# A change to a kernel

A Trainium2 kernel in Tile for eight cores. Each change is traced through the code before it is run; then its result is given, and at the end why.

## The inputs

From the reference program:

~~~python
D_MODEL = 1024
BATCH = 1
SEQ = 256
DEPTH = 2
GRID_W = 64
CTX_LEN = 256
BLOCK_Q = 128
RET_CHUNK = 128
ROPE_THETA = 10000.0
EPS = 1e-6
RET_HEADS = 8
RET_HEAD_DIM = 64
GQA_HEADS = 8
GQA_KV_HEADS = 2
GQA_HEAD_DIM = 64
GQA_GROUP = GQA_HEADS // GQA_KV_HEADS
MLA_HEADS = 8
MLA_Q_RANK = 384
MLA_KV_RANK = 256
MLA_NOPE = 64
MLA_ROPE = 32
MLA_V = 64
FFN_DIM = 2816
N_EXPERTS = 8
TOP_K = 2
EXPERT_DIM = 3584
RET_W = RET_HEADS * RET_HEAD_DIM
GQA_QW = GQA_HEADS * GQA_HEAD_DIM
GQA_KW = GQA_KV_HEADS * GQA_HEAD_DIM
L0_WIDTHS = (RET_W, RET_W, RET_W, RET_W, GQA_QW, GQA_KW, GQA_KW)
L0_IN = sum(L0_WIDTHS)
L0_SPLITS = tuple(int(v) for v in np.cumsum(L0_WIDTHS)[:-1])
L1_WIDTHS = (MLA_Q_RANK, MLA_KV_RANK, MLA_ROPE)
L1_IN = sum(L1_WIDTHS)
L1_SPLITS = tuple(int(v) for v in np.cumsum(L1_WIDTHS)[:-1])
kernel_name = "hybrid_retention_gqa_mla_moe_dit"
~~~

The reference program's inputs, by name, type and shape, before any split over the cores:

~~~text
x: bfloat16 [1, 256, 1024]
c: bfloat16 [1, 1024]
ctx: bfloat16 [1, 256, 1024]
c_ctx: bfloat16 [1024]
l0_ada_w: bfloat16 [1024, 6144]
l0_ada_b: bfloat16 [6144]
l0_norm1_g: bfloat16 [1024]
l0_norm2_g: bfloat16 [1024]
l0_w_in: bfloat16 [1024, 2816]
l0_ret_log_decay: bfloat16 [2, 8]
l0_q_norm_g: bfloat16 [64]
l0_k_norm_g: bfloat16 [64]
l0_w_out: bfloat16 [1024, 1024]
l0_ffn_w1: bfloat16 [1024, 2816]
l0_ffn_w3: bfloat16 [1024, 2816]
l0_ffn_w2: bfloat16 [2816, 1024]
l1_ada_w: bfloat16 [1024, 6144]
l1_ada_b: bfloat16 [6144]
l1_norm1_g: bfloat16 [1024]
l1_norm2_g: bfloat16 [1024]
l1_w_in: bfloat16 [1024, 672]
l1_q_lora_g: bfloat16 [384]
l1_kv_lora_g: bfloat16 [256]
l1_w_uq: bfloat16 [384, 768]
l1_w_ukv: bfloat16 [256, 1024]
l1_q_nope_g: bfloat16 [64]
l1_q_rope_g: bfloat16 [32]
l1_k_nope_g: bfloat16 [64]
l1_k_rope_g: bfloat16 [32]
l1_w_out: bfloat16 [512, 1024]
l1_router: bfloat16 [1024, 8]
l1_exp_w1: bfloat16 [8, 1024, 3584]
l1_exp_w3: bfloat16 [8, 1024, 3584]
l1_exp_w2: bfloat16 [8, 3584, 1024]
~~~

## The kernel

This version passes the check below. Parts that the changes do not touch are left out, as marked.

~~~python
import numpy as np
import concourse.bass as bass
from concourse import mybir
BF = mybir.dt.bfloat16
F32 = mybir.dt.float32
ACT = mybir.ActivationFunctionType
ALU = mybir.AluOpType
AX = mybir.AxisListType
GROUPS = [list(range(8))]
EPS = 1e-6
NE = 8
AXES = ("core_a", "core_b", "hbm")
DBG = None
def input_shard_spec():
    a = AXES
    return {
        "x": (None, a, None),
        "ctx": (None, a, None),
        "c": (None, a),
        "c_ctx": (a,),
        "l0_ada_w": (a, None),
        "l1_ada_w": (a, None),
# ... lines 23 to 29 left out
def rope_tables(rot_dim):
    n = 256
    row = np.repeat(np.arange(4), 64).astype(np.float32)
    col = np.tile(np.arange(64), 4).astype(np.float32)
    ad = rot_dim // 2
    inv = (10000.0 ** (-np.arange(0, ad, 2, dtype=np.float32) / ad)).astype(np.float32)
    ang = np.concatenate([row[:, None] * inv, col[:, None] * inv], axis=-1)
    return (np.repeat(np.cos(ang), 2, axis=1).astype(np.float32),
            np.repeat(np.sin(ang), 2, axis=1).astype(np.float32))
def kernel(tc, ins, outs):
    nc = tc.nc
    V, S, G, T, SP = nc.vector, nc.scalar, nc.gpsimd, nc.tensor, nc.sync
# ... lines 42 to 47 left out
    ENG = [mybir.EngineType.PE, mybir.EngineType.Activation, mybir.EngineType.DVE]
    pid = SP.partition_id()
    with tc.sbuf_pool(name="sb", bufs=1) as P, \
         tc.psum_pool(name="ps", bufs=1) as PS, \
         tc.manual_schedule(engines={mybir.EngineType.SP}):
        END = {"cc": 0, "xtok": 0, "vst": 0, "lgst": 0, "ada0": 1, "ada1": 1, "wqk": 1, "wtk": 1, "lg": 1, "grow": 1, "tcb": 1, "tsb": 1,
# ... lines 54 to 62 left out
        CAP = 207 * 1024
        st = [0]
        placed = []
        ESTART = [3, 3, 3, 4, 5, 6, 7.1, 7.2]
        ESLOT = [0, 1, 2, 3, 4, 5, 0, 1]
        EBYTES = 7168 + 7168 + 8192
        for e in range(NE):
            placed.append((CAP - EBYTES * (ESLOT[e] + 1), EBYTES, ESTART[e], 7 + 0.1 * e))
        def sb(shape, dt, name, end=None):
            n = 2 if dt == BF else 4
            for x in shape[1:]:
                n *= x
            n = (n + 31) // 32 * 32
            a, b = st[0], END.get(name, 8) if end is None else end
            busy = sorted((o, m) for o, m, c, d in placed if c <= b and a <= d)
            if b <= 2:
                off = CAP - n
                for o, m in sorted(busy, key=lambda t: -(t[0] + t[1])):
                    if o < off + n and off < o + m:
                        off = o - n
                off = off // 32 * 32
            else:
                off = 0
                for o, m in busy:
                    if o < off + n and off < o + m:
                        off = o + m
            if not (0 <= off and off + n <= CAP): print("FAIL", name, n, a, b, [x for x in sorted(placed) if x[2] <= b and a <= x[3]])
            assert 0 <= off and off + n <= CAP, (name, off, n)
            placed.append((off, n, a, b))
            return P.tile(shape, dt, name=name, tag=name, offset=off)
        nt_ = [0]
        def tmp(shape, dt, name):
            nt_[0] += 1
            return sb(shape, dt, f"{name}_{nt_[0]}", end=st[0])
        bcount = [0]
        brange = [0, 8]
        def bank(dt=F32, at=None, n=1):
            if at is None:
                at = brange[0] + bcount[0] % (brange[1] - brange[0])
                bcount[0] += 1
            return PS.tile([128, n * (512 if dt == F32 else 1024)], dt, name=f"bank{at}", tag=f"bank{at}_{n}", offset=2048 * at)
        def dbg(name, ap):
            if DBG is not None:
                d = nc.dram_tensor("dbg_" + name, list(ap.shape), ap.dtype)
                nc.gpsimd.dma_start(out=d[:], in_=ap)
                DBG.append("dbg_" + name)
        def after(tile_elem, src_elem, eng=None):
            (eng or G).tensor_copy(tile_elem, src_elem)
        cc = sb([128, 2], BF, "cc")
        SP.dma_start(out=cc[:, 0:1], in_=ins["c"][0].unsqueeze(1))
        S.dma_start(out=cc[:, 1:2], in_=ins["c_ctx"][:].unsqueeze(1))
        ada0 = sb([128, 6144], BF, "ada0")
        SP.dma_start(out=ada0[:, 0:2048], in_=ins["l0_ada_w"][:, 0:2048])
        xtok = sb([64, 1024], BF, "xtok")
        SP.dma_start(out=xtok[0:32, :], in_=ins["x"][0])
        SP.dma_start(out=xtok[32:64, :], in_=ins["ctx"][0])
        lg = sb([128, 2], BF, "lg")
        for i in range(2):
            SP.dma_start(out=lg[:, i:i + 1],
                         in_=ins["l0_ret_log_decay"][i:i + 1, bass.ds(pid, 1)].broadcast_to([128, 1]))
        vst = sb([128, 128], BF, "vst")
        SP.dma_start(out=vst[0:48, :], in_=ins["l0_ada_b"].rearrange("(a p) -> a p", p=128))
        SP.dma_start(out=vst[48:96, :], in_=ins["l1_ada_b"].rearrange("(a p) -> a p", p=128))
# ... lines 126 to 128 left out
        SP.dma_start(out=lgst[0:3, :], in_=ins["l1_q_lora_g"].rearrange("(a p) -> a p", p=128))
        SP.dma_start(out=lgst[3:5, :], in_=ins["l1_kv_lora_g"].rearrange("(a p) -> a p", p=128))
# ... lines 131 to 139 left out
        def head_loads(dep):
# ... lines 141 to 145 left out
            SP.dma_start(out=wtk[:, :, 128:192], in_=win[:, :, bass.ds(pid * 64 + 2048, 64)])
            SP.dma_start(out=wtk[:, :, 192:256], in_=win[:, :, bass.ds(kvg * 64 + 2560, 64)])
            SP.dma_start(out=wtk[:, :, 256:320], in_=win[:, :, bass.ds(kvg * 64 + 2688, 64)])
            SP.dma_start(out=wtk[:, :, 0:64], in_=win[:, :, bass.ds(pid * 64 + 1024, 64)])
            SP.dma_start(out=wtk[:, :, 64:128], in_=win[:, :, bass.ds(pid * 64 + 1536, 64)])
            o = 0
            for k, n in (("l0_q_norm_g", 64), ("l0_k_norm_g", 64), ("l1_q_nope_g", 64), ("l1_k_nope_g", 64),
                         ("l1_q_rope_g", 32), ("l1_k_rope_g", 32)):
                SP.dma_start(out=grow[:, o:o + n], in_=ins[k][:].unsqueeze(0).broadcast_to([128, n]))
                goff[k] = o
                o += n
            SP.dma_start(out=tcb[:], in_=cosb[:].rearrange("(t p) n -> p t n", p=128))
            SP.dma_start(out=tsb[:], in_=sinb[:].rearrange("(t p) n -> p t n", p=128))
        idf = sb([128, 128], F32, "idf")
        G.memset(idf[:], 1.0)
        G.affine_select(out=idf[:], in_=idf[:], pattern=[[-1, 128]], compare_op=ALU.is_equal, fill=0.0,
                        base=0, channel_multiplier=1)
        ident = sb([128, 128], BF, "ident")
        V.tensor_copy(ident[:], idf[:])
        one1 = sb([128, 128], BF, "one1")
        V.memset(one1[:], 1.0)
        zer = sb([128, 512], BF, "zer")
        V.memset(zer[:], 0.0)
        triU = sb([128, 128], BF, "triU")
        G.affine_select(out=triU[:], in_=one1[:], pattern=[[1, 128]], compare_op=ALU.is_gt, fill=0.0, base=0, channel_multiplier=-1)
        triE = sb([8, 3, 8], BF, "triE")
        G.affine_select(out=triE[:, 0:2, :], in_=one1[0:8, 0:16].rearrange("p (a e) -> p a e", a=2), pattern=[[0, 2], [1, 8]],
                        compare_op=ALU.is_gt, fill=0.0, base=0, channel_multiplier=-1)
        G.affine_select(out=triE[:, 2, :], in_=one1[0:8, 0:8], pattern=[[1, 8]],
                        compare_op=ALU.is_equal, fill=0.0, base=0, channel_multiplier=-1)
        iot = sb([128, 512], mybir.dt.float16, "iot")
        G.iota(iot[:], pattern=[[1, 512]], base=1, channel_multiplier=0, allow_small_or_imprecise_dtypes=True)
        onesd = sb([128, 128], BF, "onesd")
        V.memset(onesd[:], 1.0 / 1024)
        I32 = mybir.dt.int32
        def rsqrt(dst, src):
            shp = list(src.shape)
            yi = tmp(shp, I32, "yi")
            V.tensor_scalar(yi[:], src.bitcast(I32), -0.5, float(0x5f375a86), op0=ALU.mult, op1=ALU.add)
            y = yi[:].bitcast(F32)
            t = tmp(shp, F32, "yt")
            for i in range(2):
                V.tensor_tensor(out=t[:], in0=y, in1=y, op=ALU.mult)
                V.scalar_tensor_tensor(t[:], t[:], -0.5, src, op0=ALU.mult, op1=ALU.mult)
                V.scalar_tensor_tensor(dst if i == 1 else y, t[:], 1.5, y, op0=ALU.add, op1=ALU.mult)
        ccf = sb([128, 2], F32, "ccf")
        V.tensor_copy(ccf[:], cc[:])
        cth = sb([128, 2], F32, "cth")
        S.activation(cth[:], ccf[:], ACT.Tanh, scale=0.5)
        ch = sb([128, 2], F32, "ch")
        V.tensor_scalar(ch[:], ccf[:], 0.5, None, op0=ALU.mult)
        scf = sb([128, 2], F32, "scf")
        V.scalar_tensor_tensor(scf[:], cth[:], 1.0, ch[:], op0=ALU.add, op1=ALU.mult)
        sc = sb([128, 2, 2], BF, "sc")
        V.tensor_copy(sc[:, 0, :], scf[:])
        V.tensor_tensor(out=sc[:, 1, :], in0=scf[:], in1=sc[:, 0, :], op=ALU.subtract)
        pv = bank(BF)
        T.transpose(pv[:, 0:128], vst[:], ident[:])
        vt = sb([128, 128], F32, "vt")
        V.tensor_copy(vt[:], pv[:, 0:128])
        pl = bank(BF)
        T.transpose(pl[:, 0:5], lgst[:], ident[0:5, 0:5])
        lgn = sb([128, 5], F32, "lgn")
        V.tensor_copy(lgn[:], pl[:, 0:5])
        def ada_part(rhs, psum, w, j0, j1):
            for j in range(j0, j1):
                T.matmul(psum[:, 4 * (j - j0):4 * (j - j0) + 4], lhsT=w[:, j * 128:(j + 1) * 128],
                         rhs=rhs[:].rearrange("p z t -> p (z t)"), start=True, stop=True)
        def allgather(dst, src, pattern):
            with tc.collective(replica_groups=GROUPS, shared_outs=[dst], sems=1) as cc_:
                (recv,) = cc_.sems
                n = cc_.remote_dma_broadcast_einops(dst, src, remote_sem=recv, repeat=pattern)
                cc_.wait_inc(recv, n, acquire=[dst])
        def alltoall(dst, src, pattern):
            with tc.collective(replica_groups=GROUPS, shared_outs=[dst], sems=1) as cc_:
                (recv,) = cc_.sems
                n = cc_.remote_dma_broadcast_einops(dst, src, remote_sem=recv, rearrange=pattern)
                cc_.wait_inc(recv, n, acquire=[dst])
        def warm_pe(n, src, at):
            wz = tmp([128, 128], BF, "wz")
            G.memset(wz[:], 0.0)
            after(wz[0:1, 0:1], src)
            pb = bank(at=at)
            for _ in range(n):
                T.matmul(pb[:], lhsT=wz[:], rhs=zer[:], start=True, stop=True)
        mod = [sb([128, 48, 2], F32, "mod0"), sb([128, 48, 2], F32, "mod1")]
        W = {}
        def weight_loads(dep):
# ... lines 234 to 255 left out
        def ada_exchange(parts, tag, rhs, fin=True):
# ... lines 257 to 268 left out
            if tag == "a":
                head_loads(pa[0:1, 0:1])
            allgather(pg[:], pa[:], "R p f -> S p R f")
            def finish():
                sm = sb([128, ncol], F32, "sm" + tag)
                V.tensor_reduce(sm[:], pg[:].rearrange("p r f -> p f r"), axis=AX.X, op=ALU.add)
                off = 0
                for (l, w, j0, j1) in parts:
                    n = j1 - j0
                    V.tensor_tensor(out=mod[l][:, j0:j1, :], in0=sm[:, off:off + 2 * n].rearrange("p (j t) -> p j t", t=2),
                                    in1=vt[:, 48 * l + j0:48 * l + j1].unsqueeze(2).broadcast_to([128, n, 2]), op=ALU.add)
                    off += 2 * n
            if not fin:
# ... lines 282 to 285 left out
        def mk_gain(l, i):
            j = 8 + 24 * i
            V.scalar_tensor_tensor(gsc[l][i][:], mod[l][:, j:j + 8, :], 1.0,
                                   vt[:, 96 + 16 * l + 8 * i:104 + 16 * l + 8 * i].unsqueeze(2).broadcast_to([128, 8, 2]),
                                   op0=ALU.add, op1=ALU.mult)
        mk_gain(0, 0)
        px = bank(BF)
        for k in range(8):
            T.transpose(px[:, k * 64:(k + 1) * 64], xtok[:, k * 128:(k + 1) * 128], ident[0:64, 0:64])
        xT = sb([128, 8, 64], F32, "xT")
        V.tensor_copy(xT[:], px[:, 0:512].rearrange("p (k t) -> p k t", t=64))
        def split(hi, lo, src):
            S.copy(hi, src)
            V.tensor_tensor(out=lo, in0=src, in1=hi, op=ALU.subtract)
        def norm_mod(dst, src, l, i, nt, tg, gain_first=True, pm=None):
            if pm is None:
                sq = tmp([128, 8, nt], BF, "sq" + tg)
                S.activation(sq[:], src, ACT.Square)
                pm = bank()
                for k in range(8):
                    T.matmul(pm[:, 0:nt], lhsT=onesd[:], rhs=sq[:, k, :], start=(k == 0), stop=(k == 7))
            ms = tmp([128, nt], F32, "ms" + tg)
            V.tensor_scalar(ms[:], pm[:, 0:nt], EPS, None, op0=ALU.add)
            r = tmp([128, nt], F32, "r" + tg)
            rsqrt(r[:], ms[:])
            xg = tmp([128, 8, nt], F32, "xg" + tg)
            s0 = mod[l][:, 24 * i:24 * i + 8, :]
            g0 = gsc[l][i][:]
            if nt == 64:
                v4 = lambda a: a.rearrange("p k (a t) -> p k a t", a=2)
                bc = lambda a: a.unsqueeze(3).broadcast_to([128, 8, 2, 32])
            else:
                v4 = lambda a: a
                bc = lambda a: a[:, :, 0:1].broadcast_to([128, 8, 32])
            rb = r[:].unsqueeze(1).broadcast_to([128, 8, nt])
            if gain_first:
                G.tensor_tensor(out=v4(xg[:]), in0=v4(src), in1=bc(g0), op=ALU.mult)
                V.tensor_tensor(out=xg[:], in0=xg[:], in1=rb, op=ALU.mult)
            else:
                V.tensor_tensor(out=xg[:], in0=src, in1=rb, op=ALU.mult)
                V.tensor_tensor(out=v4(xg[:]), in0=v4(xg[:]), in1=bc(g0), op=ALU.mult)
            V.tensor_tensor(out=v4(dst), in0=v4(xg[:]), in1=bc(s0), op=ALU.add)
        def residual(dst, psum, prev, gate, nt, sq, pm, k0, k1, kb=0):
            d, p, g = dst[:, k0:k1, :], psum[:, nt * (k0 - kb):nt * (k1 - kb)], gate[:, k0:k1]
            if nt == 64:
                V.tensor_tensor(out=d.rearrange("p k (a t) -> p k a t", a=2), in0=p.rearrange("p (k a t) -> p k a t", a=2, t=32), in1=g, op=ALU.mult)
            else:
                V.tensor_tensor(out=d, in0=p.rearrange("p (k t) -> p k t", t=nt), in1=g, op=ALU.mult)
            V.tensor_tensor(out=d, in0=d, in1=prev[:, k0:k1, :], op=ALU.add)
            S.activation(sq[:, k0:k1, :], d, ACT.Square)
            if pm is not None:
                for k in range(k0, k1):
                    T.matmul(pm[:, 0:nt], lhsT=onesd[:], rhs=sq[:, k, :], start=(k == 0), stop=(k == 7))
        hf = sb([128, 8, 64], F32, "hf")
        h1 = sb([128, 2, 8, 64], BF, "h1")
# ... lines 341 to 345 left out
        hA = sb([128, 2, 8, 2, 8, 32], BF, "hA")
        with tc.collective(replica_groups=GROUPS, shared_outs=[hA[:]], sems=4) as cc_:
            for a in range(2):
                for z in range(2):
                    n = cc_.remote_dma_broadcast_einops(hA[:, z, :, a], h1[:, z, :, 32 * a:32 * a + 32], remote_sem=cc_.sems[2 * z + a],
                                                        repeat="R p k t -> S p k R t")
            after(ada0[0:1, 2048:2049], h1[0:1, 1, 7, 63:64])
            SP.dma_start(out=ada0[:, 2048:6144], in_=ins["l0_ada_w"][:, 2048:6144])
            after(ada1[0:1, 0:1], h1[0:1, 1, 7, 63:64])
            SP.dma_start(out=ada1[:], in_=ins["l1_ada_w"][:])
            for a in range(2):
                for z in range(2):
                    cc_.wait_inc(cc_.sems[2 * z + a], n, acquire=[hA[:, z, :, a]])
        st[0] = 1
        sc2 = sb([128, 2, 2], BF, "sc2", end=1)
        def late_ada(dep):
            after(sc2[0:1, 0, 0:1], dep, V)
            V.tensor_copy(sc2[:], sc[:])
            return ada_exchange([(0, ada0, 16, 48)], "b", [sc2], fin=False)
# ... lines 365 to 384 left out
        V.tensor_tensor(out=dA[:], in0=dA[:], in1=t2[:], op=ALU.add)
# ... lines 386 to 388 left out
        V.tensor_tensor(out=dB[:], in0=t1[:], in1=t2[:], op=ALU.add)
# ... lines 390 to 401 left out
        def tok_lhs(hall, z, k, i):
            return hall[:, z, k].rearrange("p a r t -> p (a r t)")[:, 128 * i:128 * i + 128]
        ZK = [(z, k) for z in range(2) for k in range(8)]
# ... lines 405 to 417 left out
        def scale_rows(i0, i1):
            c = slice(2 * i0, 2 * i1)
            V.tensor_scalar(qs[:, c], qs[:, c], EPS, None, op0=ALU.add)
            rsqrt(qr[:, c], qs[:, c])
            V.tensor_tensor(out=aqk[:, i0:i1], in0=rp[:, i0:i1],
                            in1=qr[:, c].rearrange("p (i z) -> p i z", z=2).unsqueeze(3).broadcast_to([128, i1 - i0, 2, 64]), op=ALU.mult)
            for i in range(i0, i1):
                T.transpose(pq[:, i * 128:(i + 1) * 128], aqk[:, i].rearrange("p z d -> p (z d)"), idf[:])
            t = slice(128 * i0, 128 * i1)
            V.tensor_copy(aqT[:, t], pq[0:64, t])
            S.copy(akT[:, t], pq[64:128, t])
# ... lines 429 to 499 left out
        def gscore(i, at):
            lo, hi = lohi(i)
            w = 128 * (hi - lo)
            pS = bank(at=at)
            T.matmul(pS[:, 0:w], lhsT=aqT[:, 128 * i:128 * i + 128], rhs=akT[:, 128 * lo:128 * hi], start=True, stop=True)
            V.tensor_reduce(nms[:, i:i + 1], pS[:, 0:w], axis=AX.X, op=ALU.max, negate=True)
            S.activation(prob[:, i, 0:w], pS[:, 0:w], ACT.Exp, bias=nms[:, i:i + 1], accum_out=sums[:, i:i + 1])
        def rscore_c(m, at):
            pB = bank(at=at)
            T.matmul(pB[:], lhsT=rkT[:, 256 + 128 * m:384 + 128 * m], rhs=rqT[:], start=True, stop=True)
            V.tensor_tensor(out=sdc[:, m, 0:256], in0=pB[:, 0:256], in1=dB[:, m, :], op=ALU.mult)
            V.tensor_tensor(out=sdc[:, m, 256:512], in0=pB[:, 256:512], in1=dA[:, m, :], op=ALU.mult)
# ... lines 512 to 551 left out
            on = sb([128, 4, 64], F32, "on")
# ... lines 553 to 572 left out
        EW = []
        def load_expert(dep):
            e = len(EW)
            o = CAP - EBYTES * (ESLOT[e] + 1)
            w1 = P.tile([128, 8, 448], BF, name=f"ew1_{e}", tag=f"ew1_{e}", offset=o)
            w3 = P.tile([128, 8, 448], BF, name=f"ew3_{e}", tag=f"ew3_{e}", offset=o + 7168)
            w2 = P.tile([128, 4, 1024], BF, name=f"ew2_{e}", tag=f"ew2_{e}", offset=o + 14336)
            EW.append((w1, w3, w2))
            if dep is not None:
                after(w1[0:1, 0, 0:1], dep)
            SP.dma_start(out=w1[:], in_=ins["l1_exp_w1"][e].rearrange("(k p) n -> p k n", p=128))
            SP.dma_start(out=w3[:], in_=ins["l1_exp_w3"][e].rearrange("(k p) n -> p k n", p=128))
            SP.dma_start(out=w2[:, 0:3, :], in_=ins["l1_exp_w2"][e][0:384, :].rearrange("(k p) n -> p k n", p=128))
            SP.dma_start(out=w2[:, 3, :], in_=ins["l1_exp_w2"][e][320:448, :])
        st[0] = 2
        def gate_bc(l, j, nt):
            g = mod[l][:, 8 * j:8 * j + 8, :]
            if nt == 64:
                return g.unsqueeze(3).broadcast_to([128, 8, 2, 32])
            return g[:, :, 0:1].broadcast_to([128, 8, 32])
# ... lines 593 to 599 left out
        G.tensor_tensor(out=s2f[:, 1], in0=mod[0][:, 24:32, :], in1=s2f[:, 0], op=ALU.subtract)
        ps2 = bank(at=3)
        FT = ((0, 128), (128, 128), (256, 96))
# ... lines 603 to 661 left out
        with tc.collective(replica_groups=GROUPS, shared_outs=[h[:] for hh in hB for h in hh] + [rB[:]], sems=5) as cc_:
# ... lines 663 to 668 left out
            for u in range(2):
                for z in range(2):
                    cc_.wait_inc(cc_.sems[2 * u + z], n, acquire=[hB[u][z][:]])
            cc_.wait_inc(cc_.sems[4], n, acquire=[rB[:]])
        st[0] = 3
        for _ in range(3):
# ... lines 675 to 707 left out
        with tc.collective(replica_groups=GROUPS, shared_outs=[f[:] for f in fr], sems=4) as cc_:
            for p in range(4):
# ... lines 710 to 717 left out
                if p > 0:
                    cc_.wait_inc(cc_.sems[p - 1], n, acquire=[fr[p - 1][:]])
            cc_.wait_inc(cc_.sems[3], n, acquire=[fr[3][:]])
        sq2 = sb([128, 8, 64], BF, "sq2", end=4)
        xg2 = sb([128, 8, 64], F32, "xgl", end=4)
# ... lines 723 to 725 left out
        def piece_sum(p):
            pz = bank(at=p)
            for r in range(8):
                for z in range(2):
                    T.matmul(pz[:, 0:128], lhsT=ident[:], rhs=fr[p][:, r, z].rearrange("p k t -> p (k t)"),
                             start=(r == 0 and z == 0), stop=(r == 7 and z == 1))
            k = slice(2 * p, 2 * p + 2)
            gb = gsc[1][0][:, k, :].unsqueeze(3).broadcast_to([128, 2, 2, 32])
            residual(x2, pz, x1, gate_bc(0, 5, 64), 64, sq2, None, 2 * p, 2 * p + 2, 2 * p)
            V.tensor_tensor(out=v4(xg2[:, k]), in0=v4(x2[:, k]), in1=gb, op=ALU.mult)
            split(h3[:, 0, k, :], h3[:, 1, k, :], xg2[:, k])
        def piece_front(p):
            for k in (2 * p, 2 * p + 1):
                for z in range(2):
                    T.matmul(pl1[0:64, 0:384], lhsT=h3[:, z, k, :], rhs=wi1[:, k, 0:384], start=(k == 0 and z == 0), stop=(k == 7 and z == 1))
                    T.matmul(pl2[0:64, 0:288], lhsT=h3[:, z, k, :], rhs=wi1[:, k, 384:672], start=(k == 0 and z == 0), stop=(k == 7 and z == 1))
        with tc.manual_schedule(engines={mybir.EngineType.SP, mybir.EngineType.PE}):
            piece_sum(0)
            for p in range(1, 4):
# ... lines 745 to 747 left out
            for k in range(8):
                T.matmul(pm3[0:64, 0:1], lhsT=sq2[:, k, :], rhs=onesd[:, 0:1], start=(k == 0), stop=(k == 7))
            piece_front(3)
        ms3 = sb([64, 1], F32, "ms3", end=4)
# ... lines 752 to 759 left out
        SP.dma_start(out=wo1[:], in_=ins["l1_w_out"].rearrange("(r p) n -> p r n", p=128))
        with tc.manual_schedule(engines={mybir.EngineType.SP, mybir.EngineType.PE, mybir.EngineType.DVE, mybir.EngineType.Activation}):
            u3 = sb([64, 672], F32, "u3", end=4)
            V.scalar_tensor_tensor(u3[:, 0:384], pl1[0:64, 0:384], r3[:], sWb[:, 0:384], op0=ALU.mult, op1=ALU.add)
# ... lines 764 to 767 left out
            after(s4b[0:1, 0, 0:1], r3[0:1, 0:1])
            G.tensor_copy(s4b[:], mod[1][:, 24:32, 0:1].broadcast_to([128, 8, 32]))
            psr = bank(at=3)
            for k in range(8):
                T.matmul(psr[0:32, 0:8], lhsT=s4b[:, k, :], rhs=rtf[:, k, :], start=(k == 0), stop=(k == 7))
            ps4 = [bank(at=h) for h in range(2)]
            for k in range(8):
                T.transpose(ps4[k // 4][0:32, 128 * (k % 4):128 * (k % 4) + 128], s4b[:, k, :], idf[:])
            lss = sb([64, 3], F32, "lss")
            junk = sb([64, 384], BF, "junk")
# ... lines 778 to 801 left out
            for k in range(6):
                T.transpose(pt6[:, 64 * k:64 * k + 64], lat[:, 128 * k:128 * k + 128], idf[0:64, 0:64])
            latf = sb([128, 6, 64], F32, "latf")
            lq = sb([128, 2, 3, 32], BF, "lq", end=5)
            lkv = sb([128, 2, 2, 64], BF, "lkv", end=5)
            lkr = sb([96, 2, 64], BF, "lkr", end=5)
            gl = lambda k0, k1, n: lgn[:, k0:k1].unsqueeze(2).broadcast_to([128, k1 - k0, n])
            p3v = lambda k0, k1: pt6[:, 64 * k0:64 * k1].rearrange("p (k t) -> p k t", t=64)
            V.tensor_tensor(out=latf[:, 3:5, :], in0=p3v(3, 5), in1=gl(3, 5, 64), op=ALU.mult)
# ... lines 811 to 817 left out
            for h in range(2):
                S.copy(s4r[:, 512 * h:512 * h + 512], ps4[h][0:32, :])
        lA = sb([128, 2, 2, 2, 8, 32], BF, "lA")
        lQ = sb([128, 2, 3, 8, 32], BF, "lQ", end=5)
        lK = sb([96, 2, 2, 8, 32], BF, "lK", end=5)
        with tc.collective(replica_groups=GROUPS, shared_outs=[lA[:], lQ[:], lK[:]], sems=4) as cc_:
            for z in range(2):
                n = cc_.remote_dma_broadcast_einops(lA[:, z], lkv[:, z].rearrange("p k (a t) -> p k a t", a=2), remote_sem=cc_.sems[z],
                                                    repeat="R p k a t -> S p k a R t")
            n = cc_.remote_dma_broadcast_einops(lQ[:].rearrange("p z k r t -> p (z k) r t"), lq[:].rearrange("p z k t -> p (z k) t"),
                                                remote_sem=cc_.sems[2], repeat="R p k t -> S p k R t")
            n = cc_.remote_dma_broadcast_einops(lK[64:96].rearrange("p z a r t -> p (z a) r t"),
                                                lkr[64:96].rearrange("p z (a t) -> p (z a) t", a=2),
                                                remote_sem=cc_.sems[3], repeat="R p k t -> S p k R t")
            for z in range(2):
                cc_.wait_inc(cc_.sems[z], n, acquire=[lA[:, z]])
            cc_.wait_inc(cc_.sems[2], n, acquire=[lQ[:]])
            cc_.wait_inc(cc_.sems[3], n, acquire=[lK[64:96]])
        st[0] = 5
        load_expert(lA[0:1, 0, 0, 0, 0, 0:1])
# ... lines 838 to 853 left out
        V.tensor_copy(qro[:], pq1[:, 0:192].rearrange("p (i d) -> p i d", d=96)[:, :, 64:96])
        S.copy(nq[:, 2:6, :], pkv[:].rearrange("p (i d) -> p i d", d=128)[:, :, 0:64])
        mv1 = sb([128, 4, 64], BF, "mv1")
        S.copy(mv1[:], pkv[:].rearrange("p (i d) -> p i d", d=128)[:, :, 64:128])
        warm_pe(19, nq[0:1, 0, 0:1], 5)
        nsq = sb([128, 6, 64], F32, "nsq")
        V.tensor_tensor(out=nsq[:], in0=nq[:], in1=nq[:], op=ALU.mult)
        rsq = sb([128, 2, 32], F32, "rsq")
        V.tensor_tensor(out=rsq[:], in0=qro[:], in1=qro[:], op=ALU.mult)
# ... lines 863 to 873 left out
        gr = growf[:, goff["l1_q_rope_g"]:goff["l1_q_rope_g"] + 32]
        V.tensor_scalar(gN[:, 0:2, :], gq.unsqueeze(1).broadcast_to([128, 2, 64]), sc96, None, op0=ALU.mult)
        V.tensor_copy(gN[:, 2:6, :], gk.unsqueeze(1).broadcast_to([128, 4, 64]))
        qC = sb([128, 2, 32], F32, "qC")
        qS = sb([128, 2, 32], F32, "qS")
        grb = gr.unsqueeze(1).broadcast_to([128, 2, 32])
        V.scalar_tensor_tensor(qC[:], tmm[:, :, 0:32], sc96, grb, op0=ALU.mult, op1=ALU.mult)
        V.scalar_tensor_tensor(qS[:], tmm[:, :, 32:64], sc96, grb, op0=ALU.mult, op1=ALU.mult)
        V.tensor_tensor(out=nq[:], in0=nq[:], in1=nr[:, 0:6].unsqueeze(2).broadcast_to([128, 6, 64]), op=ALU.mult)
        qcat = sb([128, 2, 96], F32, "qcat")
        kn = sb([128, 4, 64], F32, "kn")
        V.tensor_tensor(out=qcat[:, :, 0:64], in0=nq[:, 0:2, :], in1=gN[:, 0:2, :], op=ALU.mult)
        V.tensor_tensor(out=kn[:], in0=nq[:, 2:6, :], in1=gN[:, 2:6, :], op=ALU.mult)
        V.tensor_tensor(out=qro[:], in0=qro[:], in1=nr[:, 6:8].unsqueeze(2).broadcast_to([128, 2, 32]), op=ALU.mult)
        qrs = sb([128, 2, 32], F32, "qrs")
        V.tensor_tensor(out=qrs[:], in0=qro[:], in1=qS[:], op=ALU.mult)
        V.tensor_tensor(out=qro[:], in0=qro[:], in1=qC[:], op=ALU.mult)
        e2 = lambda a, e: a.rearrange("p i (d e) -> p i d e", e=2)[:, :, :, e]
        V.tensor_tensor(out=e2(qcat[:, :, 64:96], 0), in0=e2(qro[:], 0), in1=e2(qrs[:], 1), op=ALU.subtract)
        V.tensor_tensor(out=e2(qcat[:, :, 64:96], 1), in0=e2(qro[:], 1), in1=e2(qrs[:], 0), op=ALU.add)
        pqt = bank()
        for i in range(2):
            T.transpose(pqt[0:96, 128 * i:128 * i + 128], qcat[:, i, :], idf[:])
        pkt = bank()
        for i in range(4):
            T.transpose(pkt[0:64, 128 * i:128 * i + 128], kn[:, i, :], idf[:])
        mqT = sb([96, 256], F32, "mqT")
        V.tensor_copy(mqT[:], pqt[0:96, 0:256])
        mkT = sb([96, 512], F32, "mkT")
        S.copy(mkT[0:64, :], pkt[0:64, 0:512])
        G.tensor_tensor(out=mkT[64:96, :], in0=fl(lK[64:96, 0]), in1=fl(lK[64:96, 1]), op=ALU.add)
        pO1, rs1 = attend(lambda i: mqT[:, 128 * i:128 * i + 128], mkT, mv1, 2, lambda i: (0, 4), "ma", BF)
        mo = sb([128, 2, 2, 64], BF, "mo")
        V.tensor_tensor(out=mo[:], in0=pO1[:, 0:128].rearrange("p (i d) -> p i d", d=64).unsqueeze(2).broadcast_to([128, 2, 2, 64]),
                        in1=rs1[:].unsqueeze(2).unsqueeze(3).broadcast_to([128, 2, 2, 64]), op=ALU.mult)
        pmo = bank(BF)
        for i in range(2):
            T.transpose(pmo[:, 128 * i:128 * i + 128], mo[:, i].rearrange("p u d -> p (u d)"), ident[:])
        moS = sb([128, 8, 32], BF, "moS")
        V.tensor_copy(moS[:], pmo[:, 0:256].rearrange("p (s t) -> p s t", t=32))
        st[0] = 6
        moR = sb([128, 8, 32], BF, "moR")
        alltoall(moR[:], moS[:], "R p S f -> S p R f")
        load_expert(moR[0:1, 0, 0:1])
        x3 = sb([128, 8, 32], F32, "x3")
        sq3 = sb([128, 8, 32], BF, "sq3", end=6)
        xg4 = sb([128, 8, 32], F32, "xg4_", end=6)
        pm4 = bank()
        with tc.manual_schedule(engines={mybir.EngineType.SP, mybir.EngineType.PE, mybir.EngineType.DVE, mybir.EngineType.Activation}):
            mc = sb([128, 4, 32], BF, "mc", end=6)
            for u, cp in ((0, V.tensor_copy), (1, S.copy)):
                cp(mc[64 * u:64 * u + 64], moR[64 * u:64 * u + 64].rearrange("p (m u) t -> p m u t", u=2)[:, :, u])
            for j in range(8):
                if j % 4 == 0:
                    pw1 = bank()
                for r in range(4):
                    T.matmul(pw1[:, 32 * (j % 4):32 * (j % 4) + 32], lhsT=wo1[:, r, 128 * j:128 * j + 128], rhs=mc[:, r, :],
                             start=(r == 0), stop=(r == 3))
                if j % 4 == 3:
                    kk = slice(j - 3, j + 1)
                    residual(x3, pw1, x2[:, :, 0:32], gate_bc(1, 2, 32), 32, sq3, None, j - 3, j + 1, j - 3)
                    V.tensor_tensor(out=xg4[:, kk], in0=x3[:, kk], in1=gsc[1][1][:, kk, 0:1].broadcast_to([128, 4, 32]), op=ALU.mult)
            for k in range(8):
                T.matmul(pm4[0:32, 0:1], lhsT=sq3[:, k, :], rhs=onesd[:, 0:1], start=(k == 0), stop=(k == 7))
            dbg("x3", x3[:])
            ms4 = sb([32, 1], F32, "ms4", end=6)
            V.tensor_scalar(ms4[:], pm4[0:32, 0:1], EPS, None, op0=ALU.add)
# ... lines 941 to 946 left out
            for k in range(8):
                T.transpose(ptk[0:32, 128 * k:128 * k + 128], xg4[:, k, :], idf[:])
            lgt = sb([32, 8], F32, "lgt")
            V.scalar_tensor_tensor(lgt[:], plg[0:32, 0:8], r4[:], sRb[:], op0=ALU.mult, op1=ALU.add)
# ... lines 951 to 977 left out
        gA = sb([128, 2, 2, 8], F32, "gA", end=7.3)
        hT = sb([128, 2, 1024], BF, "hT", end=7)
        with tc.collective(replica_groups=GROUPS, shared_outs=[gA[:], hT[:]], sems=4) as cc_:
            for z in range(2):
                n = cc_.remote_dma_broadcast_einops(gA[:, z].rearrange("p a e -> p (a e)"),
                                                    gm[16 * z:16 * z + 16].rearrange("p a e -> p (a e)"), remote_sem=cc_.sems[z],
                                                    repeat="R p f -> S (R p) f")
            for z in range(2):
                n = cc_.remote_dma_broadcast_einops(hT[:, z, :], hK[16 * z:16 * z + 16, :], remote_sem=cc_.sems[2 + z],
                                                    repeat="R p f -> S (R p) f")
            for z in range(2):
                cc_.wait_inc(cc_.sems[z], n, acquire=[gA[:, z]])
            for z in range(2):
                cc_.wait_inc(cc_.sems[2 + z], n, acquire=[hT[:, z, :]])
        pu = [bank(at=f) for f in range(4)]
        pgy = [bank(at=4, n=2), bank(at=6, n=2)]
        for b_ in pu:
            T.matmul(b_[:], lhsT=zer[:, 0:128], rhs=zer[:], start=True, stop=True)
        for b_ in pgy:
            for h in range(2):
                T.matmul(b_[:, 512 * h:512 * h + 512], lhsT=zer[:, 0:128], rhs=zer[:], start=True, stop=True)
        brange[:] = [4, 8]
        st[0] = 7
        mkb = sb([128, 2, 8], BF, "mkb", end=7)
        V.tensor_copy(mkb[:], gA[:, :, 1, :])
        pps, pps2, pc8, poff = pu
        for z in range(2):
            T.matmul(pc8[0:8, 0:1], lhsT=mkb[:, z, :], rhs=one1[:, 0:1], start=(z == 0), stop=(z == 1))
        cntB = sb([8, 128], BF, "cntB", end=7)
        V.tensor_copy(cntB[:], pc8[0:8, 0:1].broadcast_to([8, 128]))
        T.matmul(pps[:, 0:16], lhsT=triU[:], rhs=mkb[:].rearrange("p z e -> p (z e)"), start=True, stop=False, skip_group_check=True)
        T.matmul(pps[:, 8:16], lhsT=one1[:], rhs=mkb[:, 0, :], start=False, stop=False, skip_group_check=True)
        T.matmul(pps2[:, 0:16], lhsT=triU[:], rhs=mkb[:].rearrange("p z e -> p (z e)"), start=True, stop=False, skip_group_check=True)
        T.matmul(pps2[:, 8:16], lhsT=one1[:], rhs=mkb[:, 0, :], start=False, stop=True, skip_group_check=True)
        T.matmul(pps[:, 0:16], lhsT=cntB[:], rhs=triE[:, 0:2, :].rearrange("p z e -> p (z e)"), start=False, stop=True, skip_group_check=True)
        T.matmul(poff[0:1, 0:16], lhsT=cntB[:, 0:1], rhs=triE[:, 1:3, :].rearrange("p z e -> p (z e)"), start=True, stop=True)
        oi = sb([1, 16], I32, "oi", end=7)
        V.tensor_copy(oi[:, 0:8], poff[0:1, 0:8])
        V.tensor_scalar(oi[:, 8:16], poff[0:1, 8:16], 1.0, None, op0=ALU.max)
        pm1 = sb([128, 2, 8], F32, "pm1", end=7.3)
        V.scalar_tensor_tensor(pm1[:], pps[:, 0:16].rearrange("p (z e) -> p z e", z=2), 1.0, gA[:, :, 1, :], op0=ALU.add, op1=ALU.mult)
        s1 = sb([128, 2], F32, "s1_", end=7.3)
        s2 = sb([128, 2], F32, "s2_", end=7.3)
        V.tensor_reduce(s2[:], pm1[:], axis=AX.X, op=ALU.max)
        V.tensor_reduce(s1[:], pm1[:], axis=AX.X, op=ALU.add)
        V.tensor_tensor(out=s1[:], in0=s1[:], in1=s2[:], op=ALU.subtract)
        rk1 = sb([128, 2, 8], F32, "rk1", end=7)
        V.scalar_tensor_tensor(rk1[:], pps2[:, 0:16].rearrange("p (z e) -> p z e", z=2), 1.0, gA[:, :, 1, :], op0=ALU.add, op1=ALU.mult)
        offs = nc.values_load_multi_w_load_instructions(
            oi[0:1, 0:8], engines=ENG[1:], min_val=0, max_val=512,
            skip_runtime_bounds_check_because="prefix sums of the counts of 512 routed slots")[1]
        cnts = nc.values_load_multi_w_load_instructions(
            oi[0:1, 8:16], engines=ENG, min_val=1, max_val=256,
            skip_runtime_bounds_check_because="an expert takes each of the 256 tokens at most once, clamped to 1")[1]
        xg = []
        Sels = [sb([128, 2, 256], BF, f"Sel{i}", end=7) for i in range(3)]
        def gather(e):
            Sel = Sels[e % 3]
            V.tensor_scalar(Sel[:, 0, :], iot[:, 0:256], rk1[:, 0, e:e + 1], None, op0=ALU.is_equal)
            V.tensor_scalar(Sel[:, 1, :], iot[:, 0:256], rk1[:, 1, e:e + 1], None, op0=ALU.is_equal)
            T.move_shape([T.shape_register(e)], [[(1, cnts[e])]])
            S.move_shape([S.shape_register(e)], [[(1, cnts[e]), (256, 4)]])
            V.move_shape([V.shape_register(e)], [[(1, cnts[e]), (256, 4)]])
            xe = sb([128, 2, 4, 256], BF, f"xg{e}", end=7 + 0.1 * e)
            xg.append(xe)
            for h in range(2):
                pg = pgy[h]
                for k in range(4):
                    for z in range(2):
                        T.matmul(pg[:, 256 * k:256 * k + 256].shape_from_register(T.shape_register(e)),
                                 lhsT=hT[:, z, 512 * h + 128 * k:512 * h + 128 * k + 128],
                                 rhs=Sel[:, z, :].shape_from_register(T.shape_register(e)), start=(z == 0), stop=(z == 1))
                eng = (S, V)[h]
                o_ = xe[:, h].shape_from_register(eng.shape_register(e))
                i_ = pg[:].rearrange("p (k s) -> p k s", k=4).shape_from_register(eng.shape_register(e))
                if h == 0:
                    S.activation(o_, i_, ACT.Copy)
                else:
                    V.tensor_copy(o_, i_)
        SGT = sb([128, 4, 256], BF, "SGT")
        def gate_matrix():
            gg = sb([128, 2, 8], F32, "gg", end=7.3)
            g1 = sb([128, 2], F32, "g1_", end=7.3)
            g2 = sb([128, 2], F32, "g2_", end=7.3)
            V.tensor_tensor(out=gg[:], in0=pm1[:], in1=s2[:].unsqueeze(2).broadcast_to([128, 2, 8]), op=ALU.is_equal)
            V.tensor_tensor(out=gg[:], in0=gg[:], in1=gA[:, :, 0, :], op=ALU.mult)
            V.tensor_reduce(g2[:], gg[:], axis=AX.X, op=ALU.add)
            V.tensor_reduce(g1[:], gA[:, :, 0, :], axis=AX.X, op=ALU.add)
            V.tensor_tensor(out=g1[:], in0=g1[:], in1=g2[:], op=ALU.subtract)
            SG = sb([128, 2, 512], BF, "SG", end=7.3)
            SGb = sb([128, 2, 512], BF, "SGb", end=7.3)
            for z in range(2):
                G.tensor_scalar(SG[:, z, :], iot[:], s1[:, z:z + 1], g1[:, z:z + 1], op0=ALU.is_equal, op1=ALU.mult)
                G.tensor_scalar(SGb[:, z, :], iot[:], s2[:, z:z + 1], g2[:, z:z + 1], op0=ALU.is_equal, op1=ALU.mult)
            G.tensor_tensor(out=SG[:], in0=SG[:], in1=SGb[:], op=ALU.add)
            pst = pu[3][:].bitcast(BF)
            for q in range(4):
                for z in range(2):
                    T.transpose(pst[:, 256 * q + 128 * z:256 * q + 128 * z + 128], SG[:, z, 128 * q:128 * q + 128], ident[:])
            S.copy(SGT[:].rearrange("p q t -> p (q t)"), pst)
        py = pgy
        ys = [sb([128, 4, 768], BF, f"ys{i}") for i in range(2)]
        th = [sb([128, 256], BF, f"eth{i}", end=7.9) for i in range(4)]
        ea = [sb([128, 4, 256], BF, f"ea{i}", end=7.9) for i in range(2)]
        for i in range(2):
            G.memset(ea[i][0:64, 3, :], 0.0)
        def sreg(e):
            return T.shape_register(e)
        def up(e):
            w1, w3, w2 = EW[e]
            for f in range(4):
                c = (0, 128, 256, 320)[f]
                lo = 64 if f == 3 else 0
                for z, w in ((0, w1), (1, w3)):
                    for k in range(8):
                        T.matmul(pu[f][:, 256 * z:256 * z + 256].shape_from_register(sreg(e)), lhsT=w[:, k, c:c + 128],
                                 rhs=xg[e][:, k // 4, k % 4, :].shape_from_register(sreg(e)), start=(k == 0), stop=(k == 7))
                S.activation(th[f][lo:128, :], pu[f][lo:128, 0:256], ACT.Silu)
                V.tensor_tensor(out=ea[e % 2][lo:128, f, :], in0=th[f][lo:128, :], in1=pu[f][lo:128, 256:512], op=ALU.mult)
        def down(e):
            w1, w3, w2 = EW[e]
            for k in range(8):
                c = 256 * (k % 4)
                for f in range(4):
                    T.matmul(py[k // 4][:, c:c + 256].shape_from_register(sreg(e)), lhsT=w2[:, f, 128 * k:128 * k + 128],
                             rhs=ea[e % 2][:, f, :].shape_from_register(sreg(e)), start=(f == 0), stop=(f == 3))
            S.copy(ys[0][:, :, bass.ds(offs[e], 256)], py[0][:].rearrange("p (k s) -> p k s", k=4))
            V.tensor_copy(ys[1][:, :, bass.ds(offs[e], 256)], py[1][:].rearrange("p (k s) -> p k s", k=4))
            st[0] = 7 + 0.1 * (e + 1)
            if len(EW) < NE:
                load_expert(None)
        for e in range(4):
            gather(e)
        up(0)
        for e in range(4, NE):
            gather(e)
        for e in range(1, NE):
            up(e)
            down(e - 1)
            if e == 3:
                gate_matrix()
        down(NE - 1)
        st[0] = 8
        ysT = sb([128, 4, 1024], BF, "ysT")
        for q in range(4):
            pt = bank(BF, at=q)
            for k in range(8):
                T.transpose(pt[:, 128 * k:128 * k + 128], ys[k // 4][:, k % 4, 128 * q:128 * q + 128], ident[:])
            if q % 2 == 0:
                S.copy(ysT[:, q, :], pt[:])
            else:
                V.tensor_copy(ysT[:, q, :], pt[:])
        yo = sb([128, 8, 8, 2, 16], BF, "yo")
        brange[:] = [0, 8]
        for k2 in range(4):
            pt = bank(at=4 + k2)
            for k in (2 * k2, 2 * k2 + 1):
                for q in range(4):
                    T.matmul(pt[:, 256 * (k % 2):256 * (k % 2) + 256], lhsT=ysT[:, q, 128 * k:128 * k + 128], rhs=SGT[:, q, :],
                             start=(q == 0), stop=(q == 3))
                src = pt[:, 256 * (k % 2):256 * (k % 2) + 256].rearrange("p (z s t) -> p s z t", z=2, t=16)
                if k % 2 == 0:
                    S.copy(yo[:, :, k], src)
                else:
                    V.tensor_copy(yo[:, :, k], src)
        yr = sb([128, 8, 8, 32], BF, "yr")
        alltoall(yr[:], yo[:].rearrange("p s k z t -> p s k (z t)"), "R p S k t -> S p R k t")
        pyz = bank()
        for r in range(8):
            T.matmul(pyz[:, 0:256], lhsT=ident[:], rhs=yr[:, r].rearrange("p k t -> p (k t)"), start=(r == 0), stop=(r == 7))
        xo = sb([128, 8, 32], F32, "xo")
        V.tensor_tensor(out=xo[:], in0=pyz[:, 0:256].rearrange("p (k t) -> p k t", t=32), in1=gate_bc(1, 5, 32), op=ALU.mult)
        xob = sb([128, 8, 32], BF, "xob")
        V.tensor_tensor(out=xob[:], in0=xo[:], in1=x3[:], op=ALU.add)
        pxo = bank(BF)
        for k in range(8):
            T.transpose(pxo[0:32, 128 * k:128 * k + 128], xob[:, k, :], ident[:])
        xot = sb([32, 1024], BF, "xot")
        V.tensor_copy(xot[:], pxo[0:32, :])
        xall = sb([32, 8, 1024], BF, "xall")
        allgather(xall[:], xot[:], "R p f -> S p R f")
        SP.dma_start(out=out.rearrange("(r t) d -> t r d", t=32), in_=xall[:])
~~~

## The check

Each version is built for the chip and then run in the instruction-level simulator with its race detector on. The run must end, and the outputs must be finite and agree with the reference within bounds. A version can fail by a data race, a semaphore race, a deadlock, NaN or inf, wrong values, a read of memory that it has not written, or a refusal by the build. The simulator fills memory that was never written with NaN and refuses most reads of bytes that still belong to an earlier tile. Tile gives a tile its slot at its first write; tiles of one tag take their slots in the order in which the code first writes them, while other ready work may be reordered; a deadlock over slots is found when the kernel is built.

## Change 1, to the kernel above

~~~diff
--- before.py
+++ after.py
@@ -164,7 +164,7 @@
         V.tensor_copy(ident[:], idf[:])
         one1 = sb([128, 128], BF, "one1")
         V.memset(one1[:], 1.0)
-        zer = sb([128, 512], BF, "zer")
+        zer = sb([128, 512], BF, "zer", end=6)
         V.memset(zer[:], 0.0)
         triU = sb([128, 128], BF, "triU")
         G.affine_select(out=triU[:], in_=one1[:], pattern=[[1, 128]], compare_op=ALU.is_gt, fill=0.0, base=0, channel_multiplier=-1)
@@ -175,7 +175,7 @@
                         compare_op=ALU.is_equal, fill=0.0, base=0, channel_multiplier=-1)
         iot = sb([128, 512], mybir.dt.float16, "iot")
         G.iota(iot[:], pattern=[[1, 512]], base=1, channel_multiplier=0, allow_small_or_imprecise_dtypes=True)
-        onesd = sb([128, 128], BF, "onesd")
+        onesd = sb([128, 128], BF, "onesd", end=6)
         V.memset(onesd[:], 1.0 / 1024)
         I32 = mybir.dt.int32
         def rsqrt(dst, src):
@@ -915,7 +915,7 @@
         moR = sb([128, 8, 32], BF, "moR")
         alltoall(moR[:], moS[:], "R p S f -> S p R f")
         load_expert(moR[0:1, 0, 0:1])
-        x3 = sb([128, 8, 32], F32, "x3")
+        x3 = sb([128, 8, 32], F32, "x3", end=6)
         sq3 = sb([128, 8, 32], BF, "sq3", end=6)
         xg4 = sb([128, 8, 32], F32, "xg4_", end=6)
         pm4 = bank()
@@ -996,6 +996,15 @@
         for b_ in pgy:
             for h in range(2):
                 T.matmul(b_[:, 512 * h:512 * h + 512], lhsT=zer[:, 0:128], rhs=zer[:], start=True, stop=True)
+        xs = sb([128, 8, 33], F32, "xs", end=6)
+        G.tensor_copy(xs[:, :, 0:32], x3[:])
+        G.tensor_copy(xs[:, :, 32:33], mod[1][:, 40:48, 0:1])
+        x3r = sb([128, 8, 33], F32, "x3r", end=6)
+        alltoall(x3r[:], xs[:], "R p S f -> S p R f")
+        x3z = sb([128, 3, 128], F32, "x3z", end=7.3)
+        for z in range(2):
+            G.tensor_copy(x3z[:, z].rearrange("p (r t) -> p r t", t=32), x3r[:, 4 * z:4 * z + 4, 0:32])
+        G.tensor_copy(x3z[:, 2], x3r[:, 0, 32:33].broadcast_to([128, 128]))
         brange[:] = [4, 8]
         st[0] = 7
         mkb = sb([128, 2, 8], BF, "mkb", end=7)
@@ -1030,9 +1039,9 @@
             oi[0:1, 8:16], engines=ENG, min_val=1, max_val=256,
             skip_runtime_bounds_check_because="an expert takes each of the 256 tokens at most once, clamped to 1")[1]
         xg = []
-        Sels = [sb([128, 2, 256], BF, f"Sel{i}", end=7) for i in range(3)]
+        Sels = [sb([128, 2, 256], BF, f"Sel{i}", end=7) for i in range(2)]
         def gather(e):
-            Sel = Sels[e % 3]
+            Sel = Sels[e % 2]
             V.tensor_scalar(Sel[:, 0, :], iot[:, 0:256], rk1[:, 0, e:e + 1], None, op0=ALU.is_equal)
             V.tensor_scalar(Sel[:, 1, :], iot[:, 0:256], rk1[:, 1, e:e + 1], None, op0=ALU.is_equal)
             T.move_shape([T.shape_register(e)], [[(1, cnts[e])]])
@@ -1055,6 +1064,7 @@
                 else:
                     V.tensor_copy(o_, i_)
         SGT = sb([128, 4, 256], BF, "SGT")
+        x3T = sb([128, 3, 128], F32, "x3T")
         def gate_matrix():
             gg = sb([128, 2, 8], F32, "gg", end=7.3)
             g1 = sb([128, 2], F32, "g1_", end=7.3)
@@ -1074,7 +1084,12 @@
             for q in range(4):
                 for z in range(2):
                     T.transpose(pst[:, 256 * q + 128 * z:256 * q + 128 * z + 128], SG[:, z, 128 * q:128 * q + 128], ident[:])
-            S.copy(SGT[:].rearrange("p q t -> p (q t)"), pst)
+            for z in range(2):
+                S.copy(SGT[:].rearrange("p q (r z t) -> p z q r t", z=2, t=16)[:, z],
+                       pst.rearrange("p (q z r t) -> p z q r t", q=4, z=2, t=16)[:, z])
+            for z in range(3):
+                T.transpose(pu[2][:, 128 * z:128 * z + 128], x3z[:, z], idf[:])
+            V.tensor_copy(x3T[:].rearrange("p z f -> p (z f)"), pu[2][:, 0:384])
         py = pgy
         ys = [sb([128, 4, 768], BF, f"ys{i}") for i in range(2)]
         th = [sb([128, 256], BF, f"eth{i}", end=7.9) for i in range(4)]
@@ -1127,33 +1142,34 @@
                 S.copy(ysT[:, q, :], pt[:])
             else:
                 V.tensor_copy(ysT[:, q, :], pt[:])
-        yo = sb([128, 8, 8, 2, 16], BF, "yo")
-        brange[:] = [0, 8]
-        for k2 in range(4):
-            pt = bank(at=4 + k2)
-            for k in (2 * k2, 2 * k2 + 1):
+        yo = [sb([128, 1024], BF, f"yo{z}") for z in range(2)]
+        yr = [sb([128, 8, 128], BF, f"yr{z}") for z in range(2)]
+        xob = [sb([128, 128], BF, f"xob{z}") for z in range(2)]
+        xall = [sb([128, 8, 128], BF, f"xall{z}") for z in range(2)]
+        xo = sb([128, 2, 128], F32, "xo")
+        for z in range(2):
+            for h in range(2):
+                pt = bank(at=4 + 2 * z + h)
                 for q in range(4):
-                    T.matmul(pt[:, 256 * (k % 2):256 * (k % 2) + 256], lhsT=ysT[:, q, 128 * k:128 * k + 128], rhs=SGT[:, q, :],
+                    T.matmul(pt[:], lhsT=SGT[:, q, 128 * z:128 * z + 128], rhs=ysT[:, q, 512 * h:512 * h + 512],
                              start=(q == 0), stop=(q == 3))
-                src = pt[:, 256 * (k % 2):256 * (k % 2) + 256].rearrange("p (z s t) -> p s z t", z=2, t=16)
-                if k % 2 == 0:
-                    S.copy(yo[:, :, k], src)
+                if h == 0:
+                    S.copy(yo[z][:, 0:512], pt[:])
                 else:
-                    V.tensor_copy(yo[:, :, k], src)
-        yr = sb([128, 8, 8, 32], BF, "yr")
-        alltoall(yr[:], yo[:].rearrange("p s k z t -> p s k (z t)"), "R p S k t -> S p R k t")
-        pyz = bank()
-        for r in range(8):
-            T.matmul(pyz[:, 0:256], lhsT=ident[:], rhs=yr[:, r].rearrange("p k t -> p (k t)"), start=(r == 0), stop=(r == 7))
-        xo = sb([128, 8, 32], F32, "xo")
-        V.tensor_tensor(out=xo[:], in0=pyz[:, 0:256].rearrange("p (k t) -> p k t", t=32), in1=gate_bc(1, 5, 32), op=ALU.mult)
-        xob = sb([128, 8, 32], BF, "xob")
-        V.tensor_tensor(out=xob[:], in0=xo[:], in1=x3[:], op=ALU.add)
-        pxo = bank(BF)
-        for k in range(8):
-            T.transpose(pxo[0:32, 128 * k:128 * k + 128], xob[:, k, :], ident[:])
-        xot = sb([32, 1024], BF, "xot")
-        V.tensor_copy(xot[:], pxo[0:32, :])
-        xall = sb([32, 8, 1024], BF, "xall")
-        allgather(xall[:], xot[:], "R p f -> S p R f")
-        SP.dma_start(out=out.rearrange("(r t) d -> t r d", t=32), in_=xall[:])
+                    V.tensor_copy(yo[z][:, 512:1024], pt[:])
+        with tc.collective(replica_groups=GROUPS, shared_outs=[t_[:] for t_ in yr + xall], sems=4) as cc_:
+            for z in range(2):
+                n = cc_.remote_dma_broadcast_einops(yr[z][:], yo[z][:].rearrange("p (s f) -> p s f", s=8), remote_sem=cc_.sems[z],
+                                                    rearrange="R p S f -> S p R f")
+            for z in range(2):
+                cc_.wait_inc(cc_.sems[z], n, acquire=[yr[z][:]])
+                pyz = bank(at=z)
+                for r in range(8):
+                    T.matmul(pyz[:, 0:128], lhsT=ident[:], rhs=yr[z][:, r, :], start=(r == 0), stop=(r == 7))
+                V.tensor_tensor(out=xo[:, z], in0=pyz[:, 0:128], in1=x3T[:, 2], op=ALU.mult)
+                V.tensor_tensor(out=xob[z][:], in0=xo[:, z], in1=x3T[:, z], op=ALU.add)
+                n2 = cc_.remote_dma_broadcast_einops(xall[z][:], xob[z][:], remote_sem=cc_.sems[2 + z], repeat="R p f -> S p R f")
+            for z in range(2):
+                cc_.wait_inc(cc_.sems[2 + z], n2, acquire=[xall[z][:]])
+        for z in range(2):
+            SP.dma_start(out=out[128 * z:128 * z + 128, :], in_=xall[z][:].rearrange("p c f -> p (c f)"))
~~~

### Trace

1. The diff, hunk by hunk.
 - `zer`, `onesd` and `x3` get `end=6` instead of the default 8.
 - After the `pgy` zeroing, at `st[0]` 6: new `xs` and `x3r` ([128,8,33] F32, end 6), an `alltoall`, and `x3z` ([128,3,128] F32, end 7.3).
 - `Sels` goes from 3 tiles to 2, with index `e % 2`.
 - New `x3T` ([128,3,128] F32). `gate_matrix` writes `SGT` in a new column order, and transposes `x3z` through `pu[2]` (bank 2).
 - The tail is rewritten: `yo`, `yr`, `xob`, `xall` as pairs, banks 4 to 7 and 0 to 1, one collective with four semaphores, two output DMAs.

2. Shortened lifetimes. Is anything read after stage 6? `zer` is last read in `T.matmul(b_[:, 512 * h:...], lhsT=zer[:, 0:128], rhs=zer[:]...)`, before `st[0] = 7`. `warm_pe` also reads it, and its last printed call is at stage 5. The last printed read of `onesd` is the `pm4` loop at stage 6. `x3` is now read last by `G.tensor_copy(xs[:, :, 0:32], x3[:])`, still at stage 6, because the old tail's `in1=x3[:]` is deleted. A stage-7 tile placed on those bytes follows the release, which depends on every accessor. No printed late read remains.

3. Space. At stage 7 the savings are `zer` 1024, `onesd` 256, `x3` 1024 and one `Sel` 1024: 3328 bytes. The additions are `x3z` 1536 and `x3T` 1536: 3072 bytes, net 256 less. At stage 6, `xs` and `x3r` add 1056 each, besides `x3z`, and are dead before the eight `xg` tiles. At stage 8, `xall` shrinks from 16384 to 4096 bytes and `xot` goes. The full total cannot be formed with lines left out, and first-fit holes are not visible. Some build risk stays, without evidence of a failure.

4. The exchange of `x3`. `x3` holds feature 128k+p and own token t at [p,k,t]. The copies fill columns 0:32 from `x3` and column 32 from `mod[1][:, 40:48, 0:1]`, which is the `gate_bc(1, 5, 32)` slice, so all 33 columns are written. With "R p S f -> S p R f", core S receives chunk k=S from each R into `x3r[:, R, :]`. For z=0, `x3z[:, 0]` takes R=0..3, tokens 0..127; for z=1, R=4..7, tokens 128..255. `x3z[:, 2]` broadcasts one [128,1] column of the gate for chunk S, and the value is the same from any R. All three planes are written before the transposes. These are GpSimd copies between SBUF tiles, which is legal. `acquire=[dst]` covers the read of `x3r`.

5. Can this exchange hang? Every core sends after its own `x3`, which needs no later SP work. SP is in manual order, and the collective stands after the `hT` collective on all cores alike. The x3 exchange waits on nothing later than the peers' same step. Nothing in the printed code points back from stage 7, so no cycle appears.

6. `Sels`. Gather 0 writes slot 0, gather 1 slot 1, gather 2 slot 0 again, and gather 7 slot 1. Gather 2's `is_equal` writes must follow gather 0's 16 matmuls that read slot 0; this is a tile dependency on the same tile, which Tile tracks. The matmuls of gather 0 depend on no gather 2. It costs overlap only.

7. `SGT` order. `gA` puts token 32r+16z+t at partition 16r+t of plane z. `pst` column 256q+128z+16r+t is therefore token 32r+16z+t. The copies write "p q (r z t)" column 32r+16z+t, so columns are now global tokens: r=0,z=1,t=0 goes to 16, and r=7,z=1,t=15 to 255. The two copies cover all 256 columns for each q. Each operand has a partition dim and three free dims. ScalarE reads bf16 from PSUM and writes SBUF, which the Trainium skill's PSUM page allows at element alignment.

8. Bank 2 in `gate_matrix`. `pu[2]` was read by `up(3)`'s Silu and multiply; the transposes follow by tile dependency. Three fp32 transposes fill 384 columns, 1536 of 2048 bytes, with `idf` fp32 matching `x3z`. VectorE then copies bank 2 while ScalarE copies bank 3, so those are different banks. Do the leftovers harm `up(4)`? It writes cnt columns, then reads all 256 of each half; the tail holds finite x3 values. Those reach only `ea` columns past the count, and `down` streams cnt columns, so they are not multiplied into a used slot. `start=(k == 0)` clears the bits first, so no sum picks up the transposed data.

9. `x3z` lifetime. `gate_matrix` runs after `down(2)`, when `st[0]` is 7.3, and `x3z` ends at 7.3, inclusive by `c <= b and a <= d`. `gg` and others allocated there cannot share its bytes.

10. The new tail product. For z and h: lhsT=`SGT[:, q, 128z:128z+128]` (slots by tokens), rhs=`ysT[:, q, 512h:512h+512]` (slots by features), 512 fp32 columns, one whole bank. Banks are 4,5 then 6,7, one group per bank with `start` at q=0 and `stop` at q=3. ScalarE evacuates h=0 and VectorE h=1, from different banks, into disjoint halves of `yo[z]`. The removed `brange[:] = [0, 8]` matters only to calls without `at`; the remaining `bank(...)` calls all give `at`.

11. The last collective. Semaphores 0 and 1 count `yr[0]` and `yr[1]`; 2 and 3 count `xall[0]` and `xall[1]`, one stream each, so no wait can be met by another send. Both `yo` sends are issued before the first wait. For z=0 the chain is wait 0, eight matmuls into bank 0, multiply, add, send on 2; z=1 uses bank 1 and semaphore 3. Could a core stall another? Core A's wait on 1 needs peers' second `yo` send, which stands before any peer's wait. The waits on 2 and 3 need `xob`, which needs only 0 and 1. All destinations are in `shared_outs`. `n2` is taken from an equal pattern for both planes, as `n` is.

12. Values. `yr[z][:, r]` is [token, own 128 features], summed over r by `ident`. `xo` multiplies by `x3T[:, 2]`, the gate along the free dim; `xob` adds `x3T[:, z]`, tokens 128z onward. VectorE takes only one tensor from PSUM here. `xall[z][:, R, :]` is feature block R, so "p c f -> p (c f)" gives features 0..1023, and rows 128z..128z+127 match the global tokens. The rounding to bf16 falls at the same points as before.

13. Weighing. The riskiest new access is the read of `x3T` in the tail from data exchanged at stage 6. It is closed by `acquire=[dst]`, by the full writes of `x3z`, and by the copy `V.tensor_copy(x3T[:]..., pu[2][:, 0:384])`. Layout, semaphores and banks agree throughout. The residual doubt is placement fragmentation (build refusal) and lines left out. The forecast is a pass.

Verdict before the run: it passes the check (chance of passing: 84 in 100).

### Result

The version passed the check.

## Why change 1 passed

A near version read memory that it had not written, or went out of bounds:

~~~text
concourse.bass_interp.WorkerFailure: Worker process crashed during simulation: 1 (exit code 1), 2 (exit code 1), 3 (exit code 1), 4 (exit code 1), 5 (exit code 1), 6 (exit code 1), 7 (exit code 1), 8 (exit code 1)
Worker 1 raised ValueError: xall0_3242: access pattern [[16384, 8], [1, 16384]] at element offset 0, with 2-byte elements, spans bytes [0, 32768) of each partition, counted from the tensor's first byte there, but the tensor's bytes there are [0, 2048). On trn2 a run past the end does not wrap into the next partition: it lands on whatever is allocated after the tensor in the same one. Keep the access inside the tensor, or allocate one tensor that covers the whole range
[cut]
~~~

From that version to this one:

~~~diff
--- before.py
+++ after.py
@@ -1004,5 +1004,5 @@
         x3z = sb([128, 3, 128], F32, "x3z", end=7.3)
         for z in range(2):
-            G.tensor_copy(x3z[:, z].rearrange("p (r t) -> p r t", t=16), x3r[:, :, 16 * z:16 * z + 16])
+            G.tensor_copy(x3z[:, z].rearrange("p (r t) -> p r t", t=32), x3r[:, 4 * z:4 * z + 4, 0:32])
         G.tensor_copy(x3z[:, 2], x3r[:, 0, 32:33].broadcast_to([128, 128]))
         brange[:] = [4, 8]
@@ -1085,5 +1085,7 @@
                 for z in range(2):
                     T.transpose(pst[:, 256 * q + 128 * z:256 * q + 128 * z + 128], SG[:, z, 128 * q:128 * q + 128], ident[:])
-            S.copy(SGT[:].rearrange("p q t -> p (q t)"), pst)
+            for z in range(2):
+                S.copy(SGT[:].rearrange("p q (r z t) -> p z q r t", z=2, t=16)[:, z],
+                       pst.rearrange("p (q z r t) -> p z q r t", q=4, z=2, t=16)[:, z])
             for z in range(3):
                 T.transpose(pu[2][:, 128 * z:128 * z + 128], x3z[:, z], idf[:])
@@ -1170,5 +1172,4 @@
             for z in range(2):
                 cc_.wait_inc(cc_.sems[2 + z], n2, acquire=[xall[z][:]])
-        ov = out.rearrange("(r z p) d -> z r p d", z=2, p=16)
         for z in range(2):
-            SP.dma_start(out=ov[z], in_=xall[z][:].rearrange("(r p) c f -> r p (c f)", p=16))
+            SP.dma_start(out=out[128 * z:128 * z + 128, :], in_=xall[z][:].rearrange("p c f -> p (c f)"))
~~~

The place most easily broken was the output write. The near version stored `xall[z][:].rearrange("(r p) c f -> r p (c f)", p=16)`. That view splits the SBUF partitions over two dims: the first steps 16 whole partitions, and the one after it steps one. The message prints the access pattern `[[16384, 8], [1, 16384]]` with 2-byte elements: 8 steps of 16 partitions, then 16 partitions × 1024 elements run as one, so 32768 bytes per partition against the tensor's 2048. The rule comes from the message and from the SBUF and DMA skill pages: an on-chip operand takes its partitions from dim 0 alone, and later steps run on inside the same partition.

The passing lines keep partition as dim 0: `xall[z][:].rearrange("p c f -> p (c f)")`, 128 partitions of 1024 elements, into `out[128 * z:128 * z + 128, :]`. That plain row range is right only if partition p of half z is token 128z+p. The reordered copy into `SGT`, `"p q (r z t) -> p z q r t"`, supplies this: source token slot 128z+16r+t goes to column 32r+16z+t. `x3r[:, 4 * z:4 * z + 4, 0:32]` puts the residual in the same order.

The trace in hindsight. The forecast was right. Steps 7, 12 and 4 decided it: token order through `SGT`, `xall` and `x3z`. Step 12 covers the output row mapping but never tests the partition dim of the SBUF source, the point where the near version failed. The mapping in step 7 is right, and so is step 12 on rounding: the old `xot` was a copy of an already bf16 `xob`. Step 8 is inexact in "the tail holds finite x3 values": after the three transposes, columns 0 to 255 of bank 2 hold `x3`, columns 256 to 383 hold the gate, and columns 384 to 511 keep what earlier matmuls left there. Its conclusion stands, because all of these are finite and reach only `ea` columns past the count. Steps 2 and 3 rest partly on left-out lines; the pass settles the doubt over placement in step 3.

To carry over. When a tail rewrite changes token order, check that the store's SBUF side keeps partition as dim 0, that the reordering is done earlier, in a free dim, or else with separate DMAs or on the DRAM side, and that every operand added together has the same order.
